# A change to a kernel

A Trainium2 kernel in Tile. Each change is traced through the code before it is run; then its result is given, and at the end why.

## The reference

~~~python
import math
import jax, jax.numpy as jnp
from jax import lax
import numpy as np
D_MODEL = 1024
BATCH = 1
SEQ = 1024
DEPTH = 2
N_MIXERS = 2
EXPAND = 2
BRANCH_WIDTH = EXPAND * D_MODEL
MEM_HEADS = 4
MEM_HEAD_DIM = 128
MEM_WIDTH = MEM_HEADS * MEM_HEAD_DIM
MIX_WIDTH = BRANCH_WIDTH - MEM_WIDTH
MEM_TOKENS = 256
DA_QK_DIM = 64
DA_V_DIM = 2 * DA_QK_DIM
DA_HEADS = MIX_WIDTH // DA_V_DIM
Q_BLOCK = 128
ROPE_THETA = 10000.0
POOL_WINDOWS = (2, 4, 8, 16)
N_POOL_GROUPS = len(POOL_WINDOWS)
POOL_GROUP_WIDTH = MIX_WIDTH // N_POOL_GROUPS
N_ATTN_LAYERS = (DEPTH + 1) // 2
N_POOL_LAYERS = DEPTH // 2
ATTN_IN_WIDTH = 3 * MIX_WIDTH + MEM_WIDTH + BRANCH_WIDTH
POOL_IN_WIDTH = MIX_WIDTH + MEM_WIDTH + BRANCH_WIDTH
POS_OFFSET_MAX = 1024
EPS = 1e-6
kernel_name = 'hybrid_diffattn_multiscale_pool_memcross'
def rms_norm(x, g):
    xf = x.astype(jnp.float32)
    y = xf * lax.rsqrt(jnp.mean(xf * xf, axis=-1, keepdims=True) + EPS)
    return (y * g.astype(jnp.float32)).astype(x.dtype)
def rope_tables(positions, dim):
    inv = ROPE_THETA ** (-jnp.arange(0, dim, 2, dtype=jnp.float32) / dim)
    ang = positions.astype(jnp.float32)[..., None] * inv
    ang = jnp.concatenate([ang, ang], axis=-1)
    return jnp.cos(ang), jnp.sin(ang)
def apply_rotary(x, cos, sin):
    x1, x2 = jnp.split(x, 2, axis=-1)
    rot = jnp.concatenate([-x2, x1], axis=-1)
    return (x.astype(jnp.float32) * cos + rot.astype(jnp.float32) * sin).astype(x.dtype)
def lambda_init_fn(layer_idx):
    return 0.8 - 0.6 * math.exp(-0.3 * layer_idx)
def diff_attention(u, positions, lam, subln_g, lambda_init):
    B, S, _ = u.shape
    q, k, v = jnp.split(u, 3, axis=-1)
    q = q.reshape(B, S, DA_HEADS, 2, DA_QK_DIM)
    k = k.reshape(B, S, DA_HEADS, 2, DA_QK_DIM)
    v = v.reshape(B, S, DA_HEADS, DA_V_DIM)
    cos, sin = rope_tables(positions, DA_QK_DIM)
    cos = cos[:, :, None, None, :]
    sin = sin[:, :, None, None, :]
    q = apply_rotary(q, cos, sin)
    k = apply_rotary(k, cos, sin)
    lf = lam.astype(jnp.float32)
    lam_full = jnp.exp(jnp.sum(lf[0] * lf[1])) - jnp.exp(jnp.sum(lf[2] * lf[3])) + lambda_init
    nb = S // Q_BLOCK
    qb = q.reshape(B, nb, Q_BLOCK, DA_HEADS, 2, DA_QK_DIM).transpose(1, 0, 2, 3, 4, 5)
    kpos = jnp.arange(S)
    scale = DA_QK_DIM ** -0.5
    def block(args):
        q_blk, start = args
        s = jnp.einsum('bqhmd,bkhmd->bhmqk', q_blk, k).astype(jnp.float32) * scale
        qpos = start + jnp.arange(Q_BLOCK)
        mask = kpos[None, :] <= qpos[:, None]
        s = jnp.where(mask, s, -jnp.inf)
        p = jax.nn.softmax(s, axis=-1)
        w = p[:, :, 0] - lam_full * p[:, :, 1]
        return jnp.einsum('bhqk,bkhe->bqhe', w.astype(v.dtype), v)
    starts = jnp.arange(nb) * Q_BLOCK
    o = lax.map(block, (qb, starts))
    o = o.transpose(1, 0, 2, 3, 4).reshape(B, S, DA_HEADS, DA_V_DIM)
    o = rms_norm(o, subln_g) * (1.0 - lambda_init)
    return o.reshape(B, S, MIX_WIDTH)
def multiscale_pool(u, w_group, scale):
    B, S, _ = u.shape
    uf = u.astype(jnp.float32)
    groups = jnp.split(uf, N_POOL_GROUPS, axis=-1)
    t_count = jnp.arange(1, S + 1)
    outs = []
    for ug, win in zip(groups, POOL_WINDOWS):
        c = jnp.cumsum(ug, axis=1)
        lag = jnp.concatenate([jnp.zeros((B, win, ug.shape[-1]), jnp.float32), c[:, :S - win]], axis=1)
        cnt = jnp.minimum(t_count, win).astype(jnp.float32)[None, :, None]
        outs.append((c - lag) / cnt - ug)
    pooled = jnp.stack(outs, axis=2).astype(u.dtype)
    mixed = jnp.einsum('bsgc,gcd->bsgd', pooled, w_group)
    return mixed.reshape(B, S, MIX_WIDTH) * scale
def memory_attention(q_mem, mem_n, w_kv):
    B, S, _ = q_mem.shape
    kv = jnp.einsum('bmd,de->bme', mem_n, w_kv)
    k, v = jnp.split(kv, 2, axis=-1)
    q = q_mem.reshape(B, S, MEM_HEADS, MEM_HEAD_DIM)
    k = k.reshape(B, MEM_TOKENS, MEM_HEADS, MEM_HEAD_DIM)
    v = v.reshape(B, MEM_TOKENS, MEM_HEADS, MEM_HEAD_DIM)
    s = jnp.einsum('bshd,bmhd->bhsm', q, k).astype(jnp.float32) * (MEM_HEAD_DIM ** -0.5)
    p = jax.nn.softmax(s, axis=-1).astype(v.dtype)
    o = jnp.einsum('bhsm,bmhd->bshd', p, v)
    return o.reshape(B, S, MEM_WIDTH)
def setup_inputs(seed: int = 0) -> dict:
    key = jax.random.key(seed)
    ks = jax.random.split(key, 16)
    f32 = jnp.float32
    x = jax.random.normal(ks[0], (BATCH, SEQ, D_MODEL), f32)
    mem = jax.random.normal(ks[1], (BATCH, MEM_TOKENS, D_MODEL), f32)
    offsets = jax.random.randint(ks[2], (BATCH, 1), 0, POS_OFFSET_MAX, dtype=jnp.int32)
    positions = (offsets + jnp.arange(SEQ, dtype=jnp.int32)[None, :]).astype(jnp.int32)
    ln_g = 1.0 + 0.02 * jax.random.normal(ks[3], (DEPTH, D_MODEL), f32)
    attn_w_in = jax.random.normal(ks[4], (N_ATTN_LAYERS, D_MODEL, ATTN_IN_WIDTH), f32) * D_MODEL ** -0.5
    attn_lambda = 0.1 * jax.random.normal(ks[5], (N_ATTN_LAYERS, 4, DA_QK_DIM), f32)
    attn_subln_g = 1.0 + 0.02 * jax.random.normal(ks[6], (N_ATTN_LAYERS, DA_V_DIM), f32)
    pool_w_in = jax.random.normal(ks[7], (N_POOL_LAYERS, D_MODEL, POOL_IN_WIDTH), f32) * D_MODEL ** -0.5
    pool_w_group = jax.random.normal(ks[8], (N_POOL_LAYERS, N_POOL_GROUPS, POOL_GROUP_WIDTH, POOL_GROUP_WIDTH), f32) * POOL_GROUP_WIDTH ** -0.5
    pool_scale = 1.0 + 0.02 * jax.random.normal(ks[9], (N_POOL_LAYERS, MIX_WIDTH), f32)
    mem_norm_g = 1.0 + 0.02 * jax.random.normal(ks[10], (D_MODEL,), f32)
    mem_w_kv = jax.random.normal(ks[11], (DEPTH, D_MODEL, 2 * MEM_WIDTH), f32) * D_MODEL ** -0.5
    w_out = jax.random.normal(ks[12], (DEPTH, BRANCH_WIDTH, D_MODEL), f32) * BRANCH_WIDTH ** -0.5
    final_g = 1.0 + 0.02 * jax.random.normal(ks[13], (D_MODEL,), f32)
    return {'x': x, 'mem': mem, 'positions': positions, 'ln_g': ln_g,
            'attn_w_in': attn_w_in, 'attn_lambda': attn_lambda, 'attn_subln_g': attn_subln_g,
            'pool_w_in': pool_w_in, 'pool_w_group': pool_w_group, 'pool_scale': pool_scale,
            'mem_norm_g': mem_norm_g, 'mem_w_kv': mem_w_kv, 'w_out': w_out, 'final_g': final_g}
def reference(x, mem, positions, ln_g, attn_w_in, attn_lambda, attn_subln_g,
              pool_w_in, pool_w_group, pool_scale, mem_norm_g, mem_w_kv, w_out, final_g):
    h = x
    mem_n = rms_norm(mem, mem_norm_g)
    for i in range(DEPTH):
        hn = rms_norm(h, ln_g[i])
        j = i // N_MIXERS
        if i % N_MIXERS == 0:
            proj = jnp.einsum('bsd,de->bse', hn, attn_w_in[j])
            u = proj[..., :3 * MIX_WIDTH]
            q_mem = proj[..., 3 * MIX_WIDTH:3 * MIX_WIDTH + MEM_WIDTH]
            gate = proj[..., 3 * MIX_WIDTH + MEM_WIDTH:]
            y = diff_attention(u, positions, attn_lambda[j], attn_subln_g[j], lambda_init_fn(i))
        else:
            proj = jnp.einsum('bsd,de->bse', hn, pool_w_in[j])
            u = proj[..., :MIX_WIDTH]
            q_mem = proj[..., MIX_WIDTH:MIX_WIDTH + MEM_WIDTH]
            gate = proj[..., MIX_WIDTH + MEM_WIDTH:]
            y = multiscale_pool(u, pool_w_group[j], pool_scale[j])
        m = memory_attention(q_mem, mem_n, mem_w_kv[i])
        z = jnp.concatenate([y, m], axis=-1) * jax.nn.silu(gate)
        h = h + jnp.einsum('bse,ed->bsd', z, w_out[i])
    return rms_norm(h, final_g)
_drawn_inputs = setup_inputs
def setup_inputs(seed=0):
    import zlib
    import numpy as np
    out = dict(_drawn_inputs(seed))
    spreads = {}
    factors = {'ln_g': 2.925,
     'attn_subln_g': 6.533,
     'pool_scale': 7.1,
     'mem_norm_g': 8.0,
     'final_g': 2.74}
    for name, (base, spread) in spreads.items():
        noise = np.random.default_rng([zlib.crc32(name.encode()), seed]).standard_normal(out[name].shape)
        drawn = base * np.exp(spread * noise) if base else spread * noise
        out[name] = __import__('jax').numpy.asarray(drawn.astype(out[name].dtype))
    for name, factor in factors.items():
        out[name] = (out[name] * factor).astype(out[name].dtype)
    return out
~~~

## The kernel

This version passes the check below. Parts that the changes do not touch are left out, as marked.

~~~python
import math
from contextlib import ExitStack
import numpy as np
import concourse.bacc as bacc
import concourse.bass as bass
import concourse.tile as tile
from concourse import mybir
from concourse.bass_utils import run_bass_kernel_spmd
F32 = mybir.dt.float32
F32R = mybir.dt.float32r
BF16 = mybir.dt.bfloat16
I32 = mybir.dt.int32
# ... lines 13 to 15 left out
DRAM = bass.MemoryType.DRAM
AX = mybir.AxisListType.X
P = 128
D = 1024
S = 1024
KT = D // P
HALF = 512
NH = 12
MH = 4
MEM = 256
EPS = 1e-6
# ... lines 27 to 42 left out
class Trunk:
    def __init__(self, tc, a):
        self.tc = tc
        self.nc = tc.nc
        self.a = a
    def build(self):
        tc = self.tc
        self.jobs = []
        self.owed = 0.0
        self.count = 0
# ... lines 53 to 58 stand in the diff
            self.const = ctx.enter_context(tc.tile_pool(name="const", bufs=1))
            self.wpool = ctx.enter_context(tc.tile_pool(name="weights", bufs=2))
            self.hpool = ctx.enter_context(tc.tile_pool(name="hidden", bufs=1))
            self.ps = ctx.enter_context(tc.tile_pool(name="psum", bufs=1, space=PSUM))
            self.dram = ctx.enter_context(tc.tile_pool(name="spill", bufs=1, space=DRAM))
            ctx.enter_context(tc.manual_schedule(engines={mybir.EngineType.PE}))
            self.setup()
            self.plan()
            self.stream = self.run_jobs()
            with tc.tile_pool(name="scale", bufs=1, reuse_waits="tile") as pool:
# ... lines 69 to 74 left out
    def tb(self, name):
        return self.ps.tile([P, HALF], F32, tag="t", bufs=2, name=name)
# ... lines 77 to 86 left out
    def load_split(self, wf, name, cols=D, dve=0, parts=1):
# ... lines 88 to 91 left out
        for lo in range(0, cols, n):
            nc.scalar.copy(wh[:, lo : lo + n], wf[:, lo : lo + n])
            for eng, c in ((nc.vector, slice(lo, lo + dve)), (nc.gpsimd, slice(lo + dve, lo + n))):
                if c.stop > c.start:
                    eng.tensor_tensor(wl[:, c], wf[:, c], wh[:, c].bitcast(F32), op=ALU.subtract)
        return wh, wl
    def mm3(self, out, sh, sl, mh, ml, first, last, more=False):
        nc = self.nc
        nc.tensor.matmul(out, sh, mh, start=first, stop=False, skip_group_check=more)
        nc.tensor.matmul(out, sh, ml, start=False, stop=False, skip_group_check=more)
        nc.tensor.matmul(out, sl, mh, start=False, stop=last, skip_group_check=more)
    def step(self, n):
        self.owed += n
        while self.owed >= 1:
            self.owed -= 1
            self.count += 1
            if next(self.stream, None) is None:
                self.owed = 0
                return
    def step_to(self, n):
        self.step(max(0, n - self.count - self.owed))
    def mark(self, name):
        def run(w):
            self.marks.add(name)
            yield True
        self.jobs.append((lambda: None, run))
        self.between(lambda: None)
    def between(self, fn):
        def run(w):
            fn()
            return iter(())
        self.jobs.append((lambda: None, run))
    def drain(self, name):
        while name not in self.marks:
            if next(self.stream, None) is None:
                break
            self.count += 1
        assert name in self.marks
        self.owed = 0.0
    def run_jobs(self):
        jobs = self.jobs
        w = jobs[0][0]()
        for i, (_, run) in enumerate(jobs):
# ... lines 135 to 137 left out
    def projection(self, src, name, evac, halves=(1, 0)):
# ... lines 139 to 141 left out
        self.jobs.append((lambda: self.load_w(src, name), run))
    def projection_pair(self, specs, first, second):
        held = []
        def load(src, name):
            w = self.load_w(src, name)
            held.append(w)
# ... lines 148 to 156 left out
        for (src, name, _), run in zip(specs, (run_first, run_second)):
            self.jobs.append((lambda src=src, name=name: load(src, name), run))
    def project(self, w, half, name, evac, bank=None):
        wh, wl = w
        out = (bank or self.pj)(f"{name}{half}")
        for k in range(KT):
            c = slice(k * P, (k + 1) * P)
# ... lines 164 to 170 left out
    def rsqrt_small(self, pool, ms, n, tag, rest=None):
        x = pool.tile([P, n], F32, tag=f"rsx{tag}", name=f"rsx{tag}")
        self.nc.vector.tensor_scalar(x, ms if rest is None else rest, EPS, None, op0=ALU.add)
        if rest is not None:
            self.nc.vector.tensor_tensor(x, x, ms, op=ALU.add)
        return self.newton(pool, x, n, tag)
    def newton(self, pool, x, n, tag):
        nc = self.nc
        yi = pool.tile([P, n], I32, tag=f"rsy{tag}", name=f"rsy{tag}")
        u = pool.tile([P, n], F32, tag=f"rsu{tag}", name=f"rsu{tag}")
        nc.vector.tensor_scalar(
            yi, x.bitcast(I32), -0.5, 1597463007.0, op0=ALU.mult, op1=ALU.add
        )
        y = yi.bitcast(F32)
        for _ in range(3):
            nc.vector.tensor_tensor(u, x, y, op=ALU.mult)
            nc.vector.scalar_tensor_tensor(u, u, -0.5, y, op0=ALU.mult, op1=ALU.mult)
            nc.vector.scalar_tensor_tensor(y, u, 1.5, y, op0=ALU.add, op1=ALU.mult)
        return y
    def mean_square(self, sqs, ones, n, name, bank=None):
        nc = self.nc
        out = (bank or self.tb)(name)
        for j in range(n):
            for i, sq in enumerate(sqs):
                nc.tensor.matmul(
                    out[:, j : j + 1], sq[:, j * P : (j + 1) * P], ones,
# ... lines 197 to 199 left out
    def diagonals(self, pool, r, n, tag, eng=None):
# ... lines 201 to 205 left out
        nc.vector.tensor_tensor(rl, r, rh.bitcast(F32), op=ALU.subtract)
        idb = self.ident.unsqueeze(1).to_broadcast([P, n, P])
        ds = []
        for part in (rh.bitcast(F32), rl):
            d = pool.tile([P, n, P], F32R, tag=f"bd{tag}", bufs=2, name=f"bd{tag}")
            eng.tensor_tensor(
                d, idb, part.unsqueeze(2).to_broadcast([P, n, P]), op=ALU.mult
            )
            ds.append(d)
        return ds
    def spread(self, ds, n, name):
        out = self.tb(name)[:, : n * P]
        for i, d in enumerate(ds):
            self.nc.tensor.matmul(
                out, self.ones_r, d.rearrange("p a b -> p (a b)"), start=(i == 0), stop=(i == 1)
# ... lines 221 to 224 left out
    def setup(self):
        nc, tc, a, const = self.nc, self.tc, self.a, self.const
        self.coef = const.tile([P, 2], F32, name="coef")
# ... lines 228 to 230 left out
        self.ident = cst[:, 0:P]
# ... lines 232 to 240 left out
        self.pscale = const.tile([P, NH], F32, name="pscale")
        nc.vector.tensor_scalar(self.pscale, g[:, 33:45], 0.5, None, op0=ALU.mult)
        self.ones_r = const.tile([P, P], F32R, name="ones_r")
        nc.scalar.activation(self.ones_r, self.ident, AF.Copy, scale=0.0, bias=1.0)
        self.inv_d = const.tile([P, 1], F32, name="inv_d")
        nc.vector.memset(self.inv_d, 1.0 / D)
        nc.scalar.activation(self.coef[:, 0:1], self.inv_d, AF.Sin)
        self.inv_v = const.tile([P, 1], F32, name="inv_v")
        nc.vector.memset(self.inv_v, 1.0 / P)
        self.z_dram = [
            [self.dram.tile([P, S], F32, name=f"z_{l}_{t}") for t in range(16)] for l in range(2)
        ]
        self.h_dram = [self.dram.tile([P, S], F32, name=f"h_{d}") for d in range(KT)]
        self.mq_dram = [
# ... lines 255 to 264 stand in the diff
            for l in range(2)
        ]
        self.mv_dram = [
            [self.dram.tile([P, HALF], F32, name=f"mv_{l}_{m}") for m in range(2)]
            for l in range(2)
        ]
    def prologue(self, pool):
        nc, a = self.nc, self.a
        xs = {}
        raw = []
        sums = [[], []]
        w = {}
        held = []
        def load_x(half, c):
            x = pool.tile([P, 2, HALF], F32, tag="eb", bufs=5, name=f"xf{half}{c}")
            nc.sync.dma_start(x, a["x"][half, :, 2 * c : 2 * c + 2, :])
            xs[half, 2 * c], xs[half, 2 * c + 1] = x[:, 0, :], x[:, 1, :]
        def hidden(half, ks):
            for d in ks:
# ... lines 284 to 290 stand in the diff
            def evac(half, out):
                fn = (self.query_evac, self.key_evac)[which]
                held.append((half, lambda: fn(0, self.qkv[0][which])(half, out)))
            for _ in self.project(w[which], half, f"{'qk'[which]}0", evac, bank):
                pass
        def spread(half):
            self.keep_spread(half)
            cols = slice(half * HALF, (half + 1) * HALF)
            c, s, r = (t[:, cols] for t in (self.cosr, self.sinr, self.rsb))
# ... lines 300 to 303 left out
            for h, fn in held:
                if h == half:
                    fn()
        load_x(1, 0)
        raw.append(self.load_dma(a["w_in0"][NH], "k0", parts=2))
        for c in range(1, 4):
            load_x(1, c)
        raw.append(self.load_dma(a["w_in0"][0], "q0"))
# ... lines 312 to 328 left out
        self.count = 4 * KT
    def memory_jobs(self, l):
# ... lines 331 to 335 left out
        def key(h):
            def run(w):
                wh, wl = w
                out = self.pj(f"mk{l}{h}")[:, :MEM]
                for k in range(KT):
                    c = slice(k * P, (k + 1) * P)
# ... lines 342 to 349 left out
            self.jobs.append((lambda: load(a["w_mk"][l, h], f"mk{l}{h}"), run))
        outs = []
        def value(kk):
            def run(w):
# ... lines 354 to 356 left out
                for m in range(2):
                    for k2 in range(2):
                        k = 2 * kk + k2
                        c = slice(k2 * HALF, (k2 + 1) * HALF)
                        t = slice(m * P, (m + 1) * P)
# ... lines 362 to 371 left out
            self.jobs.append((lambda: load(a["w_mv"][l, kk], f"mv{l}{kk}"), run))
        return key, value
    def load_memory(self):
        nc, a, sp = self.nc, self.a, self.kpool
        mf = sp.tile([P, KT, MEM], F32, name="mf")
# ... lines 377 to 380 left out
        for k in range(KT):
            h = sp.tile([P, MEM], F32R, name=f"mh{k}")
            l = sp.tile([P, MEM], F32R, name=f"ml{k}")
            gk = self.mem_g[:, k : k + 1]
            nc.scalar.activation(h, mf[:, k, :], AF.Copy, scale=gk)
            nc.vector.scalar_tensor_tensor(
                l, mf[:, k, :], gk, h.bitcast(F32), op0=ALU.mult, op1=ALU.subtract
            )
            self.mh.append(h)
            self.ml.append(l)
# ... lines 391 to 394 left out
        while n > 1:
            n //= 2
            nc.vector.tensor_tensor(mf[:, :n], mf[:, :n], mf[:, n : 2 * n], op=ALU.add)
        self.msq = mf[:, 0]
    def mem_means(self):
        ms = self.mean_square([self.msq], self.inv_d, 2, "ms_mem")
        with self.tc.high_priority(offset=SOON):
            self.rsm = self.rsqrt_small(self.kpool, ms, 2, "m")
            self.mem_diag = self.diagonals(self.kpool, self.rsm, 2, "m", self.nc.vector)
    def mem_spread(self):
        self.rsmb = self.kpool.tile([P, MEM], F32, name="rsmb")
        self.nc.scalar.copy(self.rsmb, self.spread(self.mem_diag, 2, "bcm"))
    def new_hidden(self, half, d, x, g):
# ... lines 408 to 412 left out
        nc.vector.scalar_tensor_tensor(l, x, gd, h.bitcast(F32), op0=ALU.mult, op1=ALU.subtract)
        self.hh[half][d] = h
        self.hl[half][d] = l
    def accumulate_square(self, pool, x, sums, d, name, tags, alone=False, by=None, add=None):
        nc = self.nc
        alone = alone and d == KT - 1
        tag, bufs = tags[0] if d == 0 else tags[1] if alone else tags[2]
        t = pool.tile([P, HALF], F32, tag=tag, bufs=bufs, name=f"ssq{name}")
        if by:
            by.tensor_tensor(t, x, x, op=ALU.mult)
        else:
            nc.scalar.activation(t, x, AF.Square)
        if d == 0 or alone:
            sums.append(t)
        else:
            (add or nc.gpsimd).tensor_tensor(sums[0], sums[0], t, op=ALU.add)
    def row_means(self, pool, sums, half, rest=None):
        ms = self.mean_square(sums, self.inv_d, 4, f"ms_h{half}", self.tb if rest is None else self.pj)
        with self.tc.high_priority(offset=SOON):
            self.row_rs = self.rsqrt_small(pool, ms, 4, "h", rest)
    def row_spread(self, half):
        bc = self.tb(f"bc_h{half}")
        for j in range(4):
            self.nc.tensor.matmul(
                bc[:, j * P : (j + 1) * P], self.row_rs[:, j : j + 1].to_broadcast([P, P]),
                self.ident, start=True, stop=True,
            )
        return bc
    def keep_spread(self, half, out=None):
        out = self.rsb[:, half * HALF : (half + 1) * HALF] if out is None else out
        self.nc.scalar.copy(out, self.row_spread(half))
        return out
    def rope_tables(self, sp):
        nc, a, cst = self.nc, self.a, self.cst
        n4 = S // 4
        pi = sp.tile([P, n4], I32, tag="wtl", bufs=2, name="pos_i")
        nc.gpsimd.dma_start(pi, a["positions"])
        ang, n = (
            sp.tile([P, n4], F32, tag="wth", bufs=2, name=f"angle{i}") for i in range(2)
        )
        trig = sp.tile([P, 2, n4], F32, tag="wtl", bufs=2, name="trig")
# ... lines 454 to 456 left out
        nc.vector.tensor_scalar(n, ang, INV2PI, MAGIC, op0=ALU.mult, op1=ALU.add)
        nc.vector.tensor_scalar(n, n, -MAGIC, None, op0=ALU.add)
        for part, x, out in ((C1, ang, ang), (C2, ang, ang), (C3, ang, s)):
            nc.vector.scalar_tensor_tensor(out, n, -part, x, op0=ALU.mult, op1=ALU.add)
        nc.vector.tensor_scalar(n, s, 0.5 * math.pi, -2.0 * math.pi, op0=ALU.is_gt, op1=ALU.mult)
        nc.vector.scalar_tensor_tensor(c, s, 0.5 * math.pi, n, op0=ALU.add, op1=ALU.add)
        nc.vector.tensor_scalar(trig, trig, 3.1415925, -3.1415925, op0=ALU.min, op1=ALU.max)
        nc.scalar.activation(trig, trig, AF.Sin)
        nc.sync.dma_start(self.trig_dram.rearrange("b f w t -> (b f) w t"), trig)
        for c in range(4):
            for w in range(2):
                nc.sync.dma_start(
                    self.trig[32 * c : 32 * c + 32, w, :].rearrange("p (b t) -> p b t", b=4),
                    self.trig_dram[:, :, w, :].rearrange("b f t -> f b t"),
# ... lines 471 to 481 stand in the diff
        sums = self.const.tile([P, 2], F32, name="lam_sums")
        nc.vector.reduce_sum(sums, prod, axis=AX)
        nc.scalar.activation(sums, sums, AF.Exp)
        nc.vector.memset(self.coef[:, 0:1], 1.0)
        nc.vector.tensor_tensor(self.coef[:, 1:2], sums[:, 1:2], sums[:, 0:1], op=ALU.subtract)
        nc.vector.tensor_scalar(
            self.coef[:, 1:2], self.coef[:, 1:2], -LAMBDA_INIT, None, op0=ALU.add
        )
    def gate_evac(self, get, box, name):
        nc = self.nc
        def evac(half, out):
            pool, bufs, tmp, nt = get()
            cols = slice(half * HALF, (half + 1) * HALF)
# ... lines 495 to 498 left out
            nc.vector.scalar_tensor_tensor(t, th, 1.0, t, op0=ALU.add, op1=ALU.mult)
            box[half] = t
        return evac
    def store_z(self, layer, t, half, z, eng=None):
        (eng or self.nc.sync).dma_start(
            self.z_dram[layer][t][:, half * HALF : (half + 1) * HALF], z
        )
    def mem_query_evac(self, get, layer, m):
        nc = self.nc
        def evac(half, out):
            pool, tag, bufs = get()
            cols = slice(half * HALF, (half + 1) * HALF)
# ... lines 511 to 514 left out
    def mem_query(self, pool, layer, m, half, bufs):
        nc = self.nc
        cols = slice(half * HALF, (half + 1) * HALF)
# ... lines 518 to 520 left out
        nc.scalar.copy(t[:, 0, :], f)
        nc.vector.tensor_tensor(t[:, 1, :], f, t[:, 0, :].bitcast(F32), op=ALU.subtract)
        return t
    def mem_kv(self, pool, layer, h):
# ... lines 525 to 533 left out
        nc.scalar.copy(t[:, 0, :], f)
        nc.vector.tensor_tensor(t[:, 1, :], f, t[:, 0, :].bitcast(F32), op=ALU.subtract)
        return t
    def mem_scores(self, pool, nm, q, kv, bufs):
        nc = self.nc
        st = pool.tile([P, 3, 4], F32, tag="mst", bufs=2, name=f"mst{nm}")
        sc = []
        for b in range(2):
            t = self.sb(f"ms{nm}{b}").rearrange("p (a m) -> p a m", a=2)
            for i in range(2):
                c = slice((2 * b + i) * P, (2 * b + i + 1) * P)
# ... lines 545 to 547 left out
                sc.append(t[:, i, :])
            nc.vector.reduce_max(st[:, 0, 2 * b : 2 * b + 2], t, axis=AX)
        nc.vector.tensor_scalar(st[:, 0, :], st[:, 0, :], -MSCALE, None, op0=ALU.mult)
        e = pool.tile([P, 4, MEM], F32, tag="me", bufs=bufs, name=f"me{nm}")
        for i in range(4):
            nc.scalar.activation(
                e[:, i, :], sc[i], AF.Exp, bias=st[:, 0, i : i + 1], scale=MSCALE,
                accum_out=st[:, 1, i : i + 1],
            )
        nc.vector.reciprocal(st[:, 2, :], st[:, 1, :])
        for i in range(4):
            nc.vector.tensor_scalar(
                e[:, i, :], e[:, i, :], st[:, 2, i : i + 1], 0.5, op0=ALU.mult, op1=ALU.mult
            )
        return e
    def mem_transpose(self, pool, nm, e, j):
        nc = self.nc
        t = self.tb(f"mt{nm}{j}")
        for i in range(4):
            nc.tensor.transpose(
                t[:, i * P : (i + 1) * P], e[:, i, j * P : (j + 1) * P], self.ident
# ... lines 569 to 571 left out
        nc.scalar.copy(wh, t)
        nc.vector.tensor_tensor(wl, t, wh.bitcast(F32), op=ALU.subtract)
        return wh, wl
    def mem_value(self, o, kv, j, w):
        nc = self.nc
        wh, wl = w
        c = slice(MEM + j * P, MEM + (j + 1) * P)
# ... lines 579 to 581 left out
    def mem_units(self, pool, layer, gates, starts, bufs=2):
# ... lines 583 to 594 left out
        def unit(m, half, at):
            nm = f"{layer}{m}{half}"
            def turn(j):
                live[nm, j] = self.mem_transpose(pool, nm, live[nm], j)
            def apply(j):
# ... lines 600 to 603 left out
                if j == 1:
                    z = pool.tile([P, HALF], F32, tag="z", bufs=2, name=f"mz{nm}")
                    nc.vector.tensor_tensor(z, o, gates[m][half], op=ALU.mult)
                    self.store_z(layer, NH + m, half, z)
            def first():
                live[nm] = scores(m, half)
            if half and m < 2:
                events.append((at - 18, lambda: load(m)))
            events.append((at - 9, first))
            for lag, fn, j in ((0, turn, 0), (1, turn, 1), (4, apply, 0), (6, apply, 1)):
                events.append((at + lag, lambda fn=fn, j=j: fn(j)))
        for (m, half), at in zip(units, starts):
            unit(m, half, at)
        base = self.count
        return [(base + at, fn) for at, fn in sorted(events, key=lambda x: x[0])]
    def play(self, events, until=None):
        while events and (until is None or events[0][0] < until):
            at, fn = events.pop(0)
            self.step_to(at)
            fn()
    def rotary(self, pool, half, out, name, scale=1.0):
        nc = self.nc
        cols = slice(half * HALF, (half + 1) * HALF)
# ... lines 627 to 635 left out
        nc.vector.tensor_tensor(f, f, rot, op=ALU.add)
        return f
    def query_evac(self, h, box):
        nc = self.nc
        def evac(half, out):
# ... lines 641 to 644 left out
            lo, hi = slice(0, 64), slice(64, 128)
            for m, own, other in ((0, lo, hi), (1, hi, lo)):
                nc.scalar.copy(t[own, m, :], f[own, :])
                nc.scalar.copy(t[other, m, :], f[own, :])
                nc.vector.tensor_tensor(
                    z[own, m, :], f[own, :], t[own, m, :].bitcast(F32), op=ALU.subtract
# ... lines 651 to 653 left out
    def key_evac(self, h, box):
        nc = self.nc
        def evac(half, out):
# ... lines 657 to 659 left out
            lo, hi = slice(0, 64), slice(64, 128)
            for m, own, other in ((0, lo, hi), (1, hi, lo)):
                nc.scalar.copy(t[own, m, :], f[own, :])
                nc.vector.tensor_tensor(
                    t[other, m, :], f[own, :], t[own, m, :].bitcast(F32), op=ALU.subtract
# ... lines 665 to 667 left out
    def value_evac(self, h, box):
        nc = self.nc
        def evac(half, out):
            pool = self.apool
            cols = slice(half * HALF, (half + 1) * HALF)
            f = pool.tile([P, HALF], F32, tag="rot", bufs=2, name=f"vf{h}{half}")
            nc.vector.tensor_tensor(f, out, self.rsb[:, cols], op=ALU.mult)
            def turn():
                t = self.tb(f"vt{h}{half}")
                for j in range(4):
                    c = slice(j * P, (j + 1) * P)
                    nc.tensor.transpose(t[:, c], f[:, c], self.ident)
                vh = pool.tile([P, HALF], F32R, tag="vh", bufs=3, name=f"vh{h}{half}")
                vl = pool.tile([P, HALF], F32R, tag="vl", bufs=3, name=f"vl{h}{half}")
                nc.scalar.copy(vh, t)
                nc.vector.tensor_tensor(vl, t, vh.bitcast(F32), op=ALU.subtract)
                box[half] = (vh, vl)
            self.turns.append((self.count + 4, turn))
        return evac
    def scores(self, pool, h, i, q, k, st):
        nc = self.nc
        n = (i + 1) * P
        half, off = divmod(i * P, HALF)
        qs = slice(off, off + P)
        size, tag = (S, "eb") if n > HALF else (HALF, "es")
        es = [
# ... lines 694 to 696 left out
        for kh in range(2 if n > HALF else 1):
            lo, hi = kh * HALF, min(n, (kh + 1) * HALF)
            w = slice(0, max(hi - lo, 256))
            sc = [self.sb(f"s{h}{i}{m}{kh}") for m in range(2)]
            for m in range(2):
                for part in range(2):
                    nc.tensor.matmul(
                        sc[m][:, w], q[half][part][:, m, qs], k[kh][:, m, w],
                        start=(part == 0), stop=(part == 1),
                    )
            for m in range(2):
                nc.vector.tensor_tensor_reduce(
                    out=es[m][:, lo:hi], in0=sc[m][:, : hi - lo],
                    in1=self.mask[:, S - n + lo : S - n + hi],
                    scale=1.0, scalar=least[m], op0=ALU.add, op1=ALU.min,
                    accum_out=st[:, kh, m : m + 1],
                )
                least[m] = st[:, kh, m : m + 1]
            self.step(2)
        for m in range(2):
            nc.scalar.activation(
                es[m][:, :n], es[m][:, :n], AF.Exp, bias=least[m], scale=-1.0,
                accum_out=st[:, 2, m : m + 1],
            )
        return es
    def combine(self, i, es, st):
# ... lines 723 to 731 stand in the diff
        )
    def turn_weights(self, pool, h, p, jj, w):
        nc = self.nc
        nm = f"{h}{p}{jj}"
        t = self.tb(f"wt{nm}")
        wh = pool.tile([P, HALF], F32R, tag="wth", bufs=2, name=f"wth{nm}")
        wl = pool.tile([P, HALF], F32R, tag="wtl", bufs=2, name=f"wtl{nm}")
        spans = [(0, HALF)]
# ... lines 740 to 743 left out
        for s in range(2):
            j = 2 * jj + s
            for b in range(2):
# ... lines 747 to 749 left out
                nc.tensor.transpose(t[:, c : c + P], w[b][:, j * P : (j + 1) * P], self.ident)
        with self.tc.high_priority(offset=SOON):
            for lo, hi in spans:
                nc.scalar.copy(wh[:, lo:hi], t[:, lo:hi])
                nc.vector.tensor_tensor(
                    wl[:, lo:hi], t[:, lo:hi], wh[:, lo:hi].bitcast(F32), op=ALU.subtract
                )
        return wh, wl
    def apply_weights(self, p, jj, w, v, o):
# ... lines 759 to 762 left out
        for s in range(2):
            j = 2 * jj + s
            vh, vl = v[j // 4]
            c = slice((j % 4) * P, (j % 4 + 1) * P)
            m = slice(s * 256, s * 256 + 256)
            ops.append((vh[:, c], vl[:, c], wh[:, m], wl[:, m]))
        seq = [(a, c) for a, b, c, d in ops] + [(b, c) for a, b, c, d in ops]
        seq += [(a, d) for a, b, c, d in ops]
        for n, (x, y) in enumerate(seq):
            nc.tensor.matmul(
                out, x, y, start=(jj == 0 and n == 0), stop=(jj == p and n == len(seq) - 1)
            )
# ... lines 775 to 806 stand in the diff
            if kind and kind[0][0] <= self.count:
                kind.pop(0)[1]()
                self.step(1)
    def plan(self):
        a = self.a
        w0, w1 = a["w_in0"], a["w_in1"]
        self.qkv = [({}, {}, {}) for _ in range(NH)]
        self.gates = [[{} for _ in range(16)] for _ in range(2)]
        def qkv(h, which):
            fn = (self.query_evac, self.key_evac, self.value_evac)[which]
            name = f"{'qkv'[which]}{h}"
            self.projection(w0[which * NH + h], name, fn(h, self.qkv[h][which]))
        def gate0(t):
            get = (lambda: (self.apool, 1, "rot", 2)) if t < NH else mget
            self.projection(
                w0[3 * NH + MH + t], f"ga{t}", self.gate_evac(get, self.gates[0][t], f"a{t}")
            )
        def mq0(m):
            get = lambda: (self.apool, "qk", 2) if m < 3 else (self.mpool, "ld", 2)
            self.projection(w0[3 * NH + m], f"mq{m}", self.mem_query_evac(get, 0, m))
        def mget():
            return self.mpool, 2, "tanh", 1
        qkv(0, 2)
        for h in range(1, NH):
# ... lines 831 to 836 left out
        gate0(NH - 1)
        mq0(2)
        self.mark("attn")
        keys, values = zip(*(self.memory_jobs(l) for l in range(2)))
        gate0(NH)
        mq0(3)
        gate0(NH + 1)
# ... lines 844 to 849 left out
        gate0(NH + 2)
# ... lines 851 to 853 left out
        gate0(NH + 3)
# ... lines 855 to 861 left out
    def plan_mixing(self, means0, spread0):
# ... lines 863 to 866 left out
        def mq1(m):
            return w1[NH + m], f"pmq{m}", self.mem_query_keep(m)
        def gate1(t):
            return w1[NH + MH + t], f"pga{t}", self.gate_keep(t)
        def u1(t):
            return w1[t], f"u{t}", self.pooled_keep(t)
        firsts = [self.pair(mq1(m), gate1(NH + m), m < 2) for m in range(MH)]
# ... lines 874 to 877 left out
        for i, p in enumerate(firsts):
# ... lines 879 to 911 left out
    def entry(self, prep, run, fetch=lambda: None):
        n = len(self.entries)
        self.entries.append((prep, fetch))
        boxes = {}
        def load():
            while self.ready < min(n + 4, len(self.entries)):
# ... lines 918 to 930 left out
            return self.box.pop(n)
        self.jobs.append((load, run))
    def split_box(self, box, f, n, by):
        self.nc.scalar.copy(box[:, 0, :n], f)
        by.tensor_tensor(box[:, 1, :n], f, box[:, 0, :n].bitcast(F32), op=ALU.subtract)
# ... lines 936 to 943 left out
    def product(self, p, n, bank=None):
        nc = self.nc
        (src0, name0, evac0), (src1, name1, evac1) = p["specs"]
        nm = f"{name0}_{name1}"
# ... lines 948 to 955 left out
        def prep(box):
# ... lines 957 to 968 left out
            by = nc.vector if n in (6, 3, 5) or p["vector"] or early else nc.gpsimd
# ... lines 970 to 1033 left out
    def slot(self, j, name, dtype=F32R):
        if j < 32:
            half, d, part = 1 - j // 16, j % 16 // 2, "hl"[j % 2]
# ... lines 1037 to 1042 left out
        by.tensor_tensor(l, f, h.bitcast(F32), op=ALU.subtract)
# ... lines 1044 to 1053 left out
        return range(KT) if half else [d for i in range(4) for d in (i, 4 + i)]
# ... lines 1055 to 1060 left out
    def blocks_second(self, bc):
# ... lines 1062 to 1072 left out
        def sub(out, a, b):
            return lambda i: v.tensor_tensor(out(i), a(i), b(i), op=ALU.subtract)
# ... lines 1075 to 1113 left out
    def attention_layer(self):
# ... lines 1115 to 1117 left out
        with tc.tile_pool(name="attn", bufs=1, reuse_waits="tile") as pool:
# ... lines 1119 to 1134 left out
            def score_block(h, i):
                q, k, _ = self.qkv[h]
                st = pool.tile([P, 4, 2], F32, tag="st", bufs=4, name=f"st{h}{i}")
                es = self.scores(pool, h, i, q, k, st)
                self.combine(i, es, st)
                ready[h, i] = es[0]
            self.step_to(44)
            score_block(0, 6)
            self.step(3)
# ... lines 1144 to 1147 left out
            self.run_hooks()
            self.step_to(58)
            self.run_hooks()
            self.step_to(60)
            groups = [(h, p, jj) for h in range(NH) for p, jj in order]
            turned = {}
            def turn(k):
                if k < len(groups):
                    h, p, jj = groups[k]
                    pair = [ready[h, 2 * p], ready[h, 2 * p + 1]]
                    turned[k] = self.turn_weights(pool, h, p, jj, pair)
            turn(0)
            o = None
            for k, (h, p, jj) in enumerate(groups):
                g = k % len(order)
                per_step = (64.0 if h + 1 < NH else 40.0) / len(order)
                if o is None:
                    o = self.ps.tile([P, HALF], F32, tag="o", name=f"o{h}{p}")
                turn(k + 1)
                todo = [x for x in ahead.get(g, ()) if h + x[0] < NH]
                self.step(1)
                for dh, i in todo:
                    score_block(h + dh, i)
                self.run_hooks()
                self.step(1)
                self.apply_weights(p, jj, turned.pop(k), self.qkv[h][2], o)
                if jj == p and p in (2, 0):
                    self.step(1)
                    half = p // 2
                    self.attend_post(pool, h, half, o, self.gates[0][h][half])
                    o = None
                self.step_to(60 + 64 * h + per_step * (g + 1))
            self.hooks = [(0, fn) for _, fn in self.hooks]
            self.step(2)
            while len(self.hooks) > 1:
                self.run_hooks()
                self.step(2)
            self.drain("attn")
            self.run_hooks()
    def pooled_keep(self, t):
        nc = self.nc
        win = WINDOWS[t // 3]
        box = {}
        def evac(half, bank, more):
            if "u" not in box:
                box["u"] = self.upool.tile([P, PAD + S], F32, tag="u", bufs=2, name=f"u{t}")
                nc.gpsimd.memset(box["u"][:, :PAD], 0.0)
            u = box["u"]
            self.land(u[:, PAD + half * HALF : PAD + (half + 1) * HALF], bank, more)
            box[half] = True
# ... lines 1198 to 1201 left out
            else:
                self.late.append(lambda: pooled(u))
        def pooled(u):
            pool = self.xpool
            s, sh, base = u, 1, 0
            while sh < win:
                nxt = pool.tile([P, PAD + S], F32, tag="ws", bufs=2, name=f"ws{t}_{sh}")
                base += sh
                n = PAD + S - base
                (nc.gpsimd if sh == 1 else nc.vector).tensor_tensor(
                    nxt[:, base:], s[:, base:], s[:, base - sh : base - sh + n], op=ALU.add
                )
                s, sh = nxt, sh * 2
            f = pool.tile([P, PAD + S], F32, tag="ws", bufs=2, name=f"pool{t}")[:, :S]
            nc.vector.scalar_tensor_tensor(
                f, s[:, PAD:], 1.0 / win, u[:, PAD:], op0=ALU.mult, op1=ALU.subtract
# ... lines 1218 to 1221 left out
            nc.vector.tensor_tensor(f[:, :b], e[:, :b], u[:, PAD : PAD + b], op=ALU.subtract)
            ph = pool.tile([P, S], F32R, tag="ph", bufs=2, name=f"ph{t}")
            pl = pool.tile([P, S], F32R, tag="pl", bufs=2, name=f"pl{t}")
            nc.scalar.copy(ph, f)
            nc.vector.tensor_tensor(pl, f, ph.bitcast(F32), op=ALU.subtract)
            self.pooled[t] = (ph, pl)
        return evac
    def group(self, gi, c):
# ... lines 1230 to 1237 left out
        def run(box):
            ph, pl = self.pooled[3 * gi + c]
            if first:
                kinds = (self.tb, self.tb, self.sb, self.sb, self.sb)
                banks = [kind(f"grp{gi}{i}") for i, kind in enumerate(kinds)]
                banks.append(self.ps.tile([P, HALF], F32, tag="o", name=f"grp{gi}5"))
                self.banks[gi] = banks
            for dt in range(3):
                for half in (1, 0):
                    out = self.banks[gi][2 * dt + half]
                    k = slice(dt * P, (dt + 1) * P)
                    cols = slice(half * HALF, (half + 1) * HALF)
# ... lines 1250 to 1252 left out
                    if c == 2:
                        t = 3 * gi + dt
                        z = self.xpool.tile([P, HALF], F32, tag="z", bufs=2, name=f"pz{t}{half}")
                        nc.vector.scalar_tensor_tensor(
                            z, out, self.pscale[:, t : t + 1], self.gates[1][t][half],
                            op0=ALU.mult, op1=ALU.mult,
                        )
                        self.store_z(1, t, half, z, nc.scalar if gi == 3 else nc.sync)
                    yield True
        self.entry(prep, run, fetch)
    def pool(self, name):
        return self.tc.tile_pool(name=name, bufs=1, reuse_waits="tile")
    def memory_layer(self):
        with self.pool("memx") as self.mpool:
            base = self.count
            units = self.mem_units(
                self.mpool, 0, self.gates[0][NH:], [100, 105, 111, 116, 122, 127, 133, 138]
            )
            units = [(base + 41, self.mem_means), (base + 47, self.mem_spread)] + units
            with self.pool("memory") as self.kpool:
                self.load_memory()
                self.play(units, base + 128)
                self.drain("memory")
            self.play(units)
            self.drain("mem0")
    def other_layers(self):
        self.nraw = 0
        self.box = {}
        self.hid = {}
        self.late = []
        with self.pool("blocks") as self.h2pool, self.pool("boxes") as self.spool:
            with self.pool("ev") as self.epool:
                with self.pool("out0") as self.opool:
                    self.drain("out0")
                with self.pool("u") as self.upool:
                    with self.pool("mem1") as self.mpool:
                        units = self.mem_units(
                            self.mpool, 1, self.gates[1][NH:], [30, 47, 39, 70, 63, 92, 85, 106],
# ... lines 1291 to 1293 left out
                    with self.pool("mix") as self.xpool:
                        for fn in self.late:
                            fn()
# ... lines 1297 to 1300 left out
    def out_jobs(self, layer):
# ... lines 1302 to 1309 left out
        def banks_of(r, half):
# ... lines 1311 to 1313 left out
            if r == 1:
                return [self.sb(f"ob{nm}{i}") for i in range(3)] + [self.tb(f"ob{nm}3")]
            return [self.tb(f"oc{nm}0"), self.ps.tile([P, HALF], F32, tag="o", name=f"oc{nm}1")]
        def operand(half, r, t):
# ... lines 1318 to 1330 left out
            nc.scalar.copy(z[:, 0, :], zf)
            nc.vector.tensor_tensor(
                z[:, 1, :], zf, z[:, 0, :].bitcast(F32), op=ALU.subtract
            )
            return z
        def chunk(half, r, kk):
            cols = slice(half * HALF, (half + 1) * HALF)
# ... lines 1338 to 1343 left out
            def run(got):
# ... lines 1345 to 1350 left out
                for k2, i in pairs:
                    if layer == 1 and half == 0 and widx == 15 and (k2, i) == pairs[-1]:
                        hs["rest"] = self.mean_square(ssum[0], self.inv_d, 4, "ms_rest")
                    c = slice((k2 * nd + i) * P, (k2 * nd + i + 1) * P)
# ... lines 1355 to 1363 left out
            self.jobs.append((load, run))
        def finish(half, d, bank):
            pool = self.opool
            cols = slice(half * HALF, (half + 1) * HALF)
# ... lines 1368 to 1381 left out
            nc.vector.tensor_tensor(h, bank, r, op=ALU.add)
            last = half == 0 and d > 4
            self.accumulate_square(
                pool, h, ssum[half], d, nm, (("ssum", 1), ("ssum_", 1), ("sqt", 2)),
                alone=layer == 1 and half == 0,
                add=nc.vector if last else None,
# ... lines 1388 to 1396 left out
        def spread(half):
# ... lines 1398 to 1406 left out
            if half:
                bc = self.opool.tile([P, HALF], F32, tag="bc", name="bcf")
                eng, by = nc.gpsimd, self.keep_spread(half, bc)
            else:
                eng, by = nc.vector, self.row_spread(half)
# ... lines 1412 to 1415 left out
        for half in (1, 0):
# ... lines 1417 to 1426 left out
def kernel(**inputs):
    f = {k: np.asarray(v) for k, v in inputs.items()}
    def rows(v, n):
# ... lines 1430 to 1485 left out
~~~

## The check

Each version is built for the chip and then run in the instruction-level simulator with its race detector on. The run must end, and the outputs must be finite and agree with the reference within bounds. A version can fail by a data race, a semaphore race, a deadlock, NaN or inf, wrong values, a read of memory that it has not written, or a refusal by the build. The simulator fills memory that was never written with NaN and refuses most reads of bytes that still belong to an earlier tile. Tile gives a tile its slot at its first write; tiles of one tag take their slots in the order in which the code first writes them, while other ready work may be reordered; a deadlock over slots is found when the kernel is built.

## Change 1, to the kernel above

~~~diff
--- before.py
+++ after.py
@@ -53,6 +53,7 @@
         self.marks = set()
         self.hooks = []
         self.turns = []
+        self.posts = []
         self.hh = [[None] * KT, [None] * KT]
         self.hl = [[None] * KT, [None] * KT]
         with ExitStack() as ctx:
@@ -255,10 +256,7 @@
             [self.dram.tile([P, S], F32, name=f"mq_{l}_{h}") for h in range(MH)]
             for l in range(2)
         ]
-        self.rs_dram = [
-            [self.dram.tile([4, P], F32, name=f"rs_{h}_{half}") for half in range(2)]
-            for h in range(NH)
-        ]
+        self.rs_dram = [self.dram.tile([8, P], F32, name=f"rs_{h}") for h in range(NH)]
         self.trig_dram = self.dram.tile([4, 32, 2, S // 4], F32, name="trig_all")
         self.mk_dram = [
             [self.dram.tile([P, MEM], F32, name=f"mk_{l}_{h}") for h in range(MH)]
@@ -284,7 +282,7 @@
                 self.new_hidden(half, d, xs[half, d], self.ln_g[0])
                 self.accumulate_square(
                     pool, xs[half, d], sums[half], d, f"x{half}{d}",
-                    (("sq", 1), ("og", 2), ("es", 4)), alone=half == 1, by=None if half else (None, nc.vector)[d % 2],
+                    (("sq", 2), ("og", 3), ("es", 4)), alone=half == 1, by=None if half else (None, nc.vector)[d % 2],
                     add=nc.vector if d > 3 else None,
                 )
         def project(which, half, bank):
@@ -471,11 +469,11 @@
                 )
     def lambda_full(self, sp):
         nc, a = self.nc, self.a
-        lam = sp.tile([P, HALF], F32, tag="z", name="lam")[:, :256].rearrange(
+        lam = sp.tile([P, HALF], F32, tag="z", bufs=2, name="lam")[:, :256].rearrange(
             "p (a b) -> p a b", a=4
         )
         nc.gpsimd.dma_start(lam, a["attn_lambda"].rearrange("o (a b) -> o a b", a=4)[0].partition_broadcast(P))
-        prod = sp.tile([P, HALF], F32, tag="sq", name="lam_prod")[:, :128].rearrange(
+        prod = sp.tile([P, HALF], F32, tag="sq", bufs=2, name="lam_prod")[:, :128].rearrange(
             "p (a b) -> p a b", a=2
         )
         nc.vector.tensor_tensor(prod, lam[:, 0:4:2, :], lam[:, 1:4:2, :], op=ALU.mult)
@@ -723,9 +721,9 @@
         nc = self.nc
         n = (i + 1) * P
         nc.vector.reciprocal(st[:, 3, :], st[:, 2, :])
-        nc.vector.tensor_tensor(st[:, 3, :], st[:, 3, :], self.coef, op=ALU.mult)
         nc.gpsimd.tensor_scalar(
-            es[1][:, :n], es[1][:, :n], st[:, 3, 1:2], 1.0, op0=ALU.mult, op1=ALU.mult
+            es[1][:, :n], es[1][:, :n], st[:, 3, 1:2], self.coef[:, 1:2],
+            op0=ALU.mult, op1=ALU.mult,
         )
         nc.vector.scalar_tensor_tensor(
             es[0][:, :n], es[0][:, :n], st[:, 3, 0:1], es[1][:, :n], op0=ALU.mult, op1=ALU.add
@@ -775,32 +773,40 @@
     def attend_post(self, pool, h, half, o, g):
         nc = self.nc
         nm = f"{h}{half}"
-        sq = pool.tile([P, HALF], F32, tag="sq", name=f"sq{nm}")
-        sh = pool.tile([P, HALF], F32R, tag="sqh", name=f"sqh{nm}")
-        sl = pool.tile([P, HALF], F32R, tag="sql", name=f"sql{nm}")
-        og = pool.tile([P, HALF], F32, tag="og", bufs=2, name=f"og{nm}")
+        sq = pool.tile([P, HALF], F32, tag="sq", bufs=2, name=f"sq{nm}")
+        og = pool.tile([P, HALF], F32, tag="og", bufs=3, name=f"og{nm}")
         with self.tc.high_priority(offset=SOON):
             nc.scalar.activation(sq, o, AF.Square)
             nc.vector.scalar_tensor_tensor(og, o, self.subln, g, op0=ALU.mult, op1=ALU.mult)
-        nc.scalar.copy(sh, sq)
-        nc.gpsimd.tensor_tensor(sl, sq, sh.bitcast(F32), op=ALU.subtract)
+        self.posts.append((half, sq, og))
+        if half:
+            return
+        posts, self.posts = self.posts, []
         def norm():
-            t = self.tb(f"ms{nm}")
-            for i, part in enumerate((sh, sl)):
-                nc.tensor.matmul(t, self.ones_r, part, start=(i == 0), stop=(i == 1))
-            x = pool.tile([P, P], F32, tag="rsxa", name=f"rsx{nm}")
-            for j in range(4):
-                p = slice(32 * j, 32 * j + 32)
-                nc.vector.tensor_scalar(
-                    x[p, :], t[p, j * P : (j + 1) * P], 1.0 / P, EPS, op0=ALU.mult, op1=ALU.add
+            t = self.tb(f"ms{nm}")[:, :8]
+            for half, sq, _ in posts:
+                for j in range(4):
+                    c = 4 * half + j
+                    nc.tensor.matmul(
+                        t[:, c : c + 1], sq[:, j * P : (j + 1) * P], self.inv_v,
+                        start=True, stop=True,
+                    )
+            y = self.rsqrt_small(pool, t, 8, "a")
+            self.hooks.insert(0, (self.count + 1, lambda: turn(y)))
+        def turn(y):
+            t = self.tb(f"rt{nm}")[:8, :P]
+            nc.tensor.transpose(t, y, self.ident)
+            row = pool.tile([8, P], F32, tag="row", name=f"row{nm}")
+            nc.scalar.copy(row, t)
+            nc.sync.dma_start(self.rs_dram[h], row)
+            rows = self.rs_dram[h].rearrange("c t -> (c t)")
+            for half, _, og in posts:
+                z = pool.tile([P, HALF], F32, tag="z", bufs=2, name=f"z{h}{half}")
+                nc.sync.dma_start(
+                    z, rows[half * HALF : (half + 1) * HALF].partition_broadcast(P)
                 )
-            y = self.newton(pool, x, P, "a")
-            row = self.rs_dram[h][half]
-            nc.sync.dma_start(row, y.rearrange("(j r) t -> j r t", j=4)[:, 0, :])
-            z = pool.tile([P, HALF], F32, tag="z", name=f"z{nm}")
-            nc.sync.dma_start(z, row.rearrange("j t -> (j t)").partition_broadcast(P))
-            nc.gpsimd.tensor_tensor(z, z, og, op=ALU.mult)
-            self.store_z(0, h, half, z)
+                nc.gpsimd.tensor_tensor(z, z, og, op=ALU.mult)
+                self.store_z(0, h, half, z)
         self.hooks.append((self.count + DUE, norm))
     def run_hooks(self):
         for kind in (self.hooks, self.turns):
~~~

### Trace

1. The hunks, in order.
   - `build`: a new empty list `self.posts`.
   - `setup`: `rs_dram` changes from `[h][half]` tiles of [4, P] to one [8, P] DRAM tile per head.
   - `prologue`: tag `sq` goes to 2 slots and `og` to 3.
   - `lambda_full`: `z` and `sq` tiles now say `bufs=2`.
   - `combine`: the multiply of `st[:, 3, :]` by `coef` is removed. The GpSimd op takes `self.coef[:, 1:2]` as its second scalar.
   - `attend_post`: `sqh` and `sql` go. Half 1 computes `sq` and `og`, stores them into `posts` and returns. Half 0 queues one `norm` per head, which writes 8 columns of a `t` bank, runs `rsqrt_small`, and queues a second hook `turn`. `turn` does a transpose, a copy to `row`, a DMA to DRAM, two broadcast loads, two multiplies and two `store_z` calls.

2. Is the `combine` value kept? Before, es[1] was scaled by r1·coef1 and es[0] by r0·coef0. `lambda_full` sets `nc.vector.memset(self.coef[:, 0:1], 1.0)`, so r0·coef0 = r0. Now es[1] is scaled by r1 and then coef1, both [P, 1] fp32 in SBUF and of one dtype. The product is the same up to rounding. The Sin write to `coef[:, 0:1]` in `setup` touches a different column from the one GpSimd now reads, and column 1 gets its final value from the `-LAMBDA_INIT` line. The removed op was DVE after a DVE reciprocal. GpSimd now reads the reciprocal's output directly, a cross-engine dependency on a tile, for which the framework generates the wait.

3. Layout of `norm`. `sq[:, j * P : (j + 1) * P]` is the stationary operand: K = 128 value dims, M = 128 tokens. `inv_v` is [P, 1] fp32 filled with 1/128, written in `setup`. Column c = 4·half + j therefore holds the mean over dims for tokens half·512 + j·128 onwards. Trips: half 1 gives c = 4..7, half 0 gives c = 0..3. All 8 columns are written before the read.

4. Do eight `start=True` matmuls in one bank disturb each other? The Trainium skill's PSUM page states that `first_mm` clears bits over the bank and quadrants but not data. Each group here is a single matmul and nothing accumulates later, so all eight columns keep their values.

5. `rsqrt_small(pool, t, 8, "a")` reads one PSUM input on DVE, adds EPS and runs three Newton steps on [P, 8]. The result is fp32 through `yi.bitcast(F32)`. Previously 1/P was applied in the same op that added EPS; now `inv_v` carries it. The value is the same.

6. `turn`: `y` [128, 8] is transposed to [8, 128] at `[:8, :P]`, with fp32 in, fp32 identity and fp32 PSUM out. ScalarE copies it to `row` [8, P], and the DMA writes all 1024 floats of `rs_dram[h]`. The flat view gives index c·128 + t, so `rows[half * 512 : (half + 1) * 512]` picks c = 4·half to 4·half + 3. This matches step 3. GpSimd multiplies SBUF by SBUF. The DRAM write followed by a read is on a tile, so a completion wait is generated.

7. Slots. `og` has 3 and one head holds 2. `sq` has 2 and one head holds 2, so the next head's half 1 needs a slot that `norm(h)`'s matmuls free. With groups p = 3, 2, 1, 0 (4+3+2+1 = 10, at 6.4 steps each), that gap is 7 groups, about 45 steps. `DUE` and `order` are in lines left out. `y` (tag `rsya`, one slot) is rewritten a head later, after its `turn` in any mid-run head. Space: three more 2048-byte slots, less 4096 for `sqh`/`sql`, less about 1440 for the three Newton tiles, plus 512 for `row`, is about +1.1 KiB. The total cannot be formed.

8. Order of halves: `score_block(0, 6)` comes first, so p = 3 leads and half 1 precedes half 0. `posts` holds two entries when half 0 arrives, and the list is swapped out before the closure is made.

9. Hook mechanics, mid run (h = 5). `run_hooks` does `kind.pop(0)[1]()` at most once per kind. `norm` is popped and then inserts `(self.count + 1, turn)` at index 0. `self.step(1)` follows, and the next group's `run_hooks` finds it due. Each of these heads is completed, since ten groups follow.

10. Hook mechanics, end of run. Is `turn` of head 11 ever called? The last group (p = 0, jj = 0) calls `attend_post(..., half 0)`, which appends `norm11` as the last entry. The loop then ends with `step_to`, with no `run_hooks`. Next:
    - `self.hooks = [(0, fn) for _, fn in self.hooks]` gives `[norm11]`, perhaps with something before it.
    - `while len(self.hooks) > 1` does not run for one entry. If `norm10` were still there, the list would go `[norm10, norm11]`, `[turn10, norm11]`, `[norm11]`, and the loop would exit. In every case it leaves `norm11` alone.
    - `self.drain("attn")`, then a single `self.run_hooks()`. It pops `norm11`, which emits the means and `y` and inserts `turn11`. The `for kind in (self.hooks, self.turns)` loop then moves to `turns`. `turn11` stays in the list.
    - `attention_layer` ends there.

11. Could a later call pick it up? `memory_layer` is printed whole, has no `run_hooks` and moves the stream only with `play` and `drain`. `play`, `step` and `drain` never look at `hooks`. The printed lines of `other_layers` have no `run_hooks` either. A few lines of `build` and `other_layers` are left out, but the `attn` pool is closed by then. The old code had one stage per hook, so one final `run_hooks()` was enough; the new two-stage chain needs two.

12. Consequence. `self.store_z(0, h, half, z)` for h = 11 is only inside `turn`. `z_dram[0][11]`, [P, S], gets no write in either half. `w_out` for layer 0 contracts all 16 z tiles. The loader in `out_jobs` is in lines left out, but the reference's z has 2048 rows, so tile 11 must be loaded. It reads DRAM never written. If the read were let through, NaN would spread to every output.

13. Forecast: steps 2 to 9 show sound arithmetic and layout. The certain fault is the lost second-stage hook of the last head, independent of scheduling. It is met first as a read of the never-written `z_dram[0][11]`, with NaN as its secondary form.

Verdict before the run: it reads memory that it has not written, or goes out of bounds (chance of passing: 4 in 100).

### Result

The version produced NaN or inf.

~~~text
NonfiniteError: z_0_11_98 has 65536 nan elements, 100%
~~~

## Trying a fix

Steps 10 and 12 found this. `z_0_11` in the message is `z_dram[0][11]`, the z tile of layer 0, head 11, which only the stranded `turn` stores; 65536 is 128 × 512, one half. One more `run_hooks` call must run `norm` before the drain.

~~~diff
--- before.py
+++ after.py
@@ -1189,4 +1189,5 @@
                 self.run_hooks()
                 self.step(2)
+            self.run_hooks()
             self.drain("attn")
             self.run_hooks()
~~~

The loop leaves only head 11's `norm`. The new call runs it and queues `turn` one count later, which its own `step(1)` reaches; the old final call then runs `turn`, so both halves are stored. One step still follows the drain, so `memory_layer` should start at the same stream position. No tag or slot is added. The remaining risk is a later fault that the NaN stop hid, or left-out lines that count on `norm` following the drain. Chance of passing: 89 in 100.

The patched version passed the check.

The pass confirms that head 11's missing stage was the whole failure; the patched version was not run on a chip. The patch cures it and keeps the change whole. It gives up only the old place of `norm11` behind the drain. "must run `norm` before the drain" is too strong: a second `self.run_hooks()` after the drain would also reach `turn11`, one step later. The unchanged start of `memory_layer` was reasoned, not checked, and partly rests on left-out lines.

## Why change 1 failed

The deciding rule comes from the code: `run_hooks` takes at most one entry per list and call, so each queued stage needs its own call. Before the change `norm` stored its half itself, and the one call after the drain was enough for the one entry that the loop left.

A chip would be harmed too: the instructions are absent, so layer 0 would use leftover DRAM bytes for head 11 (not run). The loader in `out_jobs` is left out, so the reading line is likely rather than seen.

The trace in hindsight. The cause was found. Steps 10 and 11 decided it: one final `run_hooks()` for a two-stage chain, and no later caller in the printed lines.

Step 13 expected a refused read first and NaN second; the run reported the NaN. It is the same fault.

The recount agrees for heads 1 to 10: 4+3+2+1 = 10 groups, 7 × 6.4 = 44.8 steps. Step 7 missed that `per_step` falls to 40/10 = 4 for head 11, so the gap before its half 1 is about 7 × 4 = 28 steps, not about 45. The space also agrees: 6144 − 4096 − 1440 + 512 = 1120 bytes. Step 7 rested on the left-out `DUE` and `order`, step 12 on the left-out loader. The message supports step 12's guess that tile 11 is loaded. The patched version keeps the arithmetic and layout of steps 2 to 6, and it passed.

To carry over. When a deferred callback is split so that its first stage queues a second, trace the flush at the end of the loop for the last item and count the calls left against the stages left.
